# A change to a kernel

A Trainium2 kernel in raw Bass. Each change is traced through the code before it is run; then its result is given, and at the end why.

## The inputs

From the reference program:

~~~python
D_MODEL = 1024
BATCH = 1
SEQ = 2048
DEPTH = 1
GDN_HEADS = 4
GDN_DK = 128
GDN_DV = 128
CONV_K = 4
CHUNK = 64
ATTN_HEADS = 8
ATTN_DH = 64
DILATED_PAIRS = ((128, 1), (512, 4), (2048, 16))
QBLK = 128
NUM_BUCKETS = 32
REL_MAX_DIST = 2048
N_GROUPS = 4
EXPERTS_PER_GROUP = 8
N_EXPERTS = N_GROUPS * EXPERTS_PER_GROUP
TOP_K = 2
D_EXPERT = 256
MOE_BLK = 128
EPS = 1e-6
NEG_INF = -1e30
GDN_QK_W = GDN_HEADS * GDN_DK
GDN_V_W = GDN_HEADS * GDN_DV
ATTN_W = ATTN_HEADS * ATTN_DH
MIX_W = GDN_V_W + ATTN_W
GDN_CONV_W = 2 * GDN_QK_W + GDN_V_W
IN_COLS = GDN_CONV_W + GDN_V_W + 2 * GDN_HEADS + 3 * ATTN_W
kernel_name = "hybrid_gdn_dilated_attn_hmoe_block"
_drawn_inputs = setup_inputs
def setup_inputs(seed: int = 0) -> dict:
    key = jax.random.key(seed)
    ks = jax.random.split(key, 22)
    f32 = jnp.float32
    D = D_MODEL
    def nrm(k, shape, scale):
        return jax.random.normal(k, shape, f32) * scale
    dt = jnp.exp(jax.random.uniform(ks[8], (DEPTH, GDN_HEADS), f32, math.log(1e-3), math.log(1e-1)))
    return {
        "x": nrm(ks[0], (BATCH, SEQ, D), 1.0),
        "c": nrm(ks[1], (BATCH, D), 1.0),
        "w_ada": nrm(ks[2], (DEPTH, D, 6 * D), 0.5 * D ** -0.5),
        "b_ada": nrm(ks[3], (DEPTH, 6 * D), 0.02),
        "norm_mix": 1.0 + nrm(ks[4], (DEPTH, D), 0.02),
        "w_in": nrm(ks[5], (DEPTH, D, IN_COLS), D ** -0.5),
        "w_conv": nrm(ks[6], (DEPTH, CONV_K, GDN_CONV_W), CONV_K ** -0.5),
        "a_log": jnp.log(jax.random.uniform(ks[7], (DEPTH, GDN_HEADS), f32, 1.0, 16.0)),
        "dt_bias": dt + jnp.log(-jnp.expm1(-dt)),
        "gdn_norm": 1.0 + nrm(ks[9], (DEPTH, GDN_DV), 0.02),
        "attn_norm": 1.0 + nrm(ks[10], (DEPTH, ATTN_W), 0.02),
        "w_out": nrm(ks[11], (DEPTH, MIX_W, D), MIX_W ** -0.5),
        "rel_bias": nrm(ks[12], (NUM_BUCKETS, ATTN_HEADS), 0.5),
        "norm_ffn": 1.0 + nrm(ks[13], (DEPTH, D), 0.02),
        "w_router_group": nrm(ks[14], (DEPTH, D, N_GROUPS), D ** -0.5),
        "w_router_expert": nrm(ks[15], (DEPTH, D, N_EXPERTS), D ** -0.5),
        "w_gate": nrm(ks[16], (DEPTH, N_EXPERTS, D, D_EXPERT), D ** -0.5),
        "w_up": nrm(ks[17], (DEPTH, N_EXPERTS, D, D_EXPERT), D ** -0.5),
        "w_down": nrm(ks[18], (DEPTH, N_EXPERTS, D_EXPERT, D), D_EXPERT ** -0.5),
        "norm_final": 1.0 + nrm(ks[19], (D,), 0.02),
    }
def setup_inputs(seed=0):
    import zlib
    import numpy as np
    out = dict(_drawn_inputs(seed))
    spreads = {}
    factors = {'norm_mix': 3.374,
     'gdn_norm': 4.375,
     'attn_norm': 3.958,
     'norm_ffn': 2.683,
     'norm_final': 2.801}
    for name, (base, spread) in spreads.items():
        noise = np.random.default_rng([zlib.crc32(name.encode()), seed]).standard_normal(out[name].shape)
        drawn = base * np.exp(spread * noise) if base else spread * noise
        out[name] = __import__('jax').numpy.asarray(drawn.astype(out[name].dtype))
    for name, factor in factors.items():
        out[name] = (out[name] * factor).astype(out[name].dtype)
    return out
~~~

## The kernel

This version passes the check below. Parts that the changes do not touch are left out, as marked.

~~~python
import concourse.bass as bass
from concourse import mybir
from contextlib import ExitStack, contextmanager
F32 = mybir.dt.float32
I32 = mybir.dt.int32
U32 = mybir.dt.uint32
ALU = mybir.AluOpType
ACT = mybir.ActivationFunctionType
AX = mybir.AxisListType
P = 128
T = 2048
NT = T // P
# ... lines 13 to 15 left out
NEG = -1e30
BANK = 512
GH = 4
GW = GH * P
CONV = 4
NCONV = 3 * GH
AH = 8
DH = 64
AW = AH * DH
BR = ((1, 16), (4, 4), (16, 1))
NB = len(BR)
BIAS_W = 384
NE = 32
NG = 4
EG = NE // NG
# ... lines 31 to 38 left out
C_NI = C_FLIP + P
# ... lines 40 to 46 left out
def bucket_constants():
# ... lines 48 to 67 left out
    one = np.zeros((NE, NB, BIAS_W), np.float32)
    off = np.full((AH, NB, BIAS_W), NEG, np.float32)
    for n, (dil, _) in enumerate(BR):
# ... lines 71 to 79 left out
class Chain:
    def __init__(self, eng, sem):
        self.eng, self.sem, self.base, self.n = eng, sem, 0, 0
    def __call__(self, ins):
        self.n += 1
        ins.then_inc(self.sem, 1)
        self.eng.wait_ge(self.sem, self.base + self.n)
    @contextmanager
    def loop(self, times, per):
        start, self.n = self.base + self.n, 0
        with self.eng.Fori(0, times) as i:
            self.base = i * per + start
            yield i
            assert self.n == per, (self.n, per)
        self.base, self.n = start + times * per, 0
class Signal:
    def __init__(self, sem, step, credit):
        self.inc, self.step, self.credit = (sem, step), step, credit
    def n(self, n):
        return self.inc[0], n * self.step + self.credit * self.step
class Room:
# ... lines 101 to 109 left out
    def sb(self, name, shape, dt=F32):
        return self.ctx.enter_context(self.nc.sbuf_tensor(f"{self.tag}_{name}", shape, dt))
    def plain(self, name):
        self.sem_list.append(self.nc.alloc_semaphore(name=f"{self.tag}_{name}"))
        return self.sem_list[-1]
    def sig(self, name, step=1, credit=1):
        s = Signal(self.plain(name), step, credit)
        self.all.append(s)
        return s
    def sigs(self, name, n=2, step=1, credit=1):
        return [self.sig(f"{name}{k}", step, credit) for k in range(n)]
# ... lines 121 to 149 left out
        ps = m.ps
# ... lines 151 to 204 left out
def project_tokens(nc, m, a):
    with Room(nc, "pt") as R:
# ... lines 207 to 218 left out
        ps = m.ps
        gain, shift = m.mod[:, D:2 * D], m.mod[:, 0:D]
        with R.block() as block:
# ... lines 222 to 229 left out
            def _(dve):
# ... lines 231 to 236 left out
                def drain(i, ahead):
                    for b in range(2):
# ... lines 239 to 246 left out
                        nc.vector.tensor_copy(m.ba[:, bass.ds((2 * i + b) * 8, 8)], ps[:, 6, 0:8]).then_inc(*ba_kept[b].inc)
# ... lines 248 to 274 left out
            def _(act):
                with act.Fori(0, NT // 2) as i:
                    for b in range(2):
# ... lines 278 to 280 left out
                        nc.scalar.copy(ht[:, b, :, :].rearrange("p k n -> p (k n)"), ps[:, 2 * b:2 * b + 2, :].rearrange("p k n -> p (k n)")).then_inc(*ht_ready[b].inc)
# ... lines 282 to 292 left out
def project_channels(nc, m, a):
    HIST = CONV - 1
    with Room(nc, "pc") as R:
# ... lines 296 to 308 left out
        ps = m.ps
        RUNS = ((0, GH, True, True), (GH, GH // 2, True, False), (NCONV // 2, AW // P, False, False))
        with R.block() as block:
# ... lines 312 to 364 left out
            def _(act):
                act.wait_ge(*zeroed.n(2))
                for first, n, conv, norm in RUNS:
                    with act.Fori(first, first + n) as i:
                        for b in range(2):
# ... lines 370 to 375 left out
                            for g in range(4):
                                act.wait_ge(*mm_done[g].n(2 * i + b + 1))
                                nc.scalar.copy(dst[:, g * BANK:(g + 1) * BANK], ps[:, g, :]).then_inc(*mm_read[g].inc)
# ... lines 379 to 381 left out
                            if norm:
# ... lines 383 to 387 left out
                                nc.scalar.activation(rs[:, 0, :], ps[:, 4:8, :].rearrange("p g n -> p (g n)"), ACT.Sqrt, bias=eps[:, :]).then_inc(*std_ready[b].inc)
            @block.vector
            def _(dve):
# ... lines 391 to 395 left out
                for first, n, conv, norm in RUNS:
                    if not conv:
                        break
                    with link.loop(n, 2 * (3 + norm)) as j:
                        i = j + first
                        for b in range(2):
# ... lines 402 to 405 left out
                            for s in range(1, CONV):
                                ins = nc.vector.scalar_tensor_tensor(cv[:, b, :], pre[:, b, s:s + T], wc[:, bass.ds((2 * i + b) * CONV + s, 1)], cv[:, b, :], ALU.mult, ALU.add)
                                if s < CONV - 1:
                                    link(ins)
                            ins.then_inc(*cv_ready[b].inc)
# ... lines 411 to 414 left out
def deltanet_gates(nc, m, a):
    N = NT * GH
    with Room(nc, "gg") as R:
# ... lines 418 to 425 left out
        ps = m.ps
        ba = m.ba[:, :].rearrange("p (t n) -> p t n", n=8)
        last = ps[:, 1, 0:N]
        with R.block() as block:
# ... lines 430 to 447 left out
            def _(act):
# ... lines 449 to 454 left out
                nc.scalar.activation(t[:, 1, :, :], t[:, 0, :, :], ACT.Ln, bias=1.0).then_inc(*sp_ready.inc)
# ... lines 456 to 458 left out
                nc.scalar.activation(t[:, 2, :, :].rearrange("p t n -> p (t n)"), m.gsum[:, :], ACT.Exp).then_inc(*eg_ready.inc)
# ... lines 460 to 465 left out
def deltanet(nc, m, a):
    LEV = 7
    with Room(nc, "gd") as R:
# ... lines 469 to 481 left out
        ps = m.ps
        S = R.sigs
# ... lines 484 to 494 left out
        o_done, ds_done, s_ready, o_ready = S("o_done"), S("ds_done"), S("s_ready"), S("o_ready")
        osq_ready, std_ready, y_out_ready, out = S("osq_ready"), R.sig("std_ready"), S("y_out_ready"), S("out", 2, 16)
        rstd_ready = R.sig("rstd_ready")
        dve_self, pool_self = R.plain("dve_self"), R.plain("pool_self")
# ... lines 499 to 503 left out
        def hs(h):
            return slice(h * P, (h + 1) * P)
        with R.block() as block:
            @block.sync
            def _(sp):
                sp.dma_start(gain[:, :], row_bc(a["gdn_norm"], P)).then_inc(*gain_in.inc)
                def load_qkv(i):
                    for b in range(2):
                        sp.wait_ge(*qg_ready[b].n(i))
                        sp.wait_ge(*ks_done[b].n(i))
                        src = m.ch_d[0:NCONV, :, bass.ds((2 * i + b) * P, P)].rearrange("c p n -> p c n")
                        sp.dma_start(qkv[:, b, :, :], src).then_inc(*qkv_in[b].inc)
# ... lines 516 to 525 left out
                sp.dma_start(m.qk[:, :, :], m.ch_d[NCONV:m.NCH, :, :].rearrange("c p n -> p c n")).then_inc(*later_in.inc)
# ... lines 527 to 535 left out
            def _(pool):
                link = Chain(pool, pool_self)
                pool.wait_ge(*gain_in.n(1))
                def decays(i):
                    for b in range(2):
                        pool.wait_ge(*rows_done[b].n(i))
                        nc.gpsimd.tensor_tensor(h4(gu[:, b, :]), c4(C_UI), m.g[:, bass.ds(2 * i + b, 1), :].rearrange("p a h -> p (a h)").unsqueeze(2).to_broadcast([P, GH, P]), ALU.mult).then_inc(*gu_ready[b].inc)
# ... lines 543 to 548 left out
                def norm(i):
                    for b in range(2):
                        pool.wait_ge(*o_ready[b].n(i + 1))
# ... lines 552 to 565 left out
            def _(pe):
# ... lines 567 to 575 left out
                with pe.Fori(0, NT // 2) as i:
                    for b in range(2):
                        B = 4 * b
                        pe.wait_ge(*gu_ready[b].n(i + 1))
                        pe.wait_ge(*o_ready[b].n(i))
# ... lines 581 to 585 left out
                        for h in range(GH):
                            last = nc.tensor.transpose(ps[:, B + 3, hs(h)], k(b, h), m.ident)
                        last.then_inc(*kt_done[b].inc)
                    for b in range(2):
                        B = 4 * b
                        pe.wait_ge(*n_ready[b].n(i + 1))
                        for h in range(GH):
                            last = nc.tensor.transpose(ps[:, B + 1, hs(h)], yy[:, b, hs(h)], m.ident)
                        last.then_inc(*nt_done[b].inc)
                        pe.wait_ge(*kg_ready[b].n(i + 1))
                        for h in range(GH):
                            last = nc.tensor.transpose(ps[:, B + 3, hs(h)], qkv[:, b, 2 * GH + h, :], m.ident)
                        last.then_inc(*vt_done[b].inc)
                    for l in range(1, LEV):
                        for b in range(2):
                            B = 4 * b
# ... lines 602 to 608 left out
                        for b in range(2):
                            B = 4 * b
# ... lines 611 to 615 left out
                    for b in range(2):
                        B = 4 * b
# ... lines 618 to 630 left out
            def _(act):
                with act.Fori(0, NT // 2) as i:
                    for b in range(2):
                        B = 4 * b
# ... lines 635 to 637 left out
                        nc.scalar.activation(qg[:, b, :], ps[:, B, :], ACT.Exp).then_inc(*erow_ready[b].inc)
                        nc.scalar.activation(d1[:, b, :], d1[:, b, :], ACT.Exp, scale=-1.0).then_inc(*dec_ready[b].inc)
                        nc.scalar.activation(d2[:, b, :], d2[:, b, :], ACT.Exp).then_inc(*dec_ready[b].inc)
                        act.wait_ge(*kt_done[b].n(i + 1))
                        act.wait_ge(*ds_done[b].n(i))
                        for h in range(GH):
                            ins = nc.scalar.activation(kg[:, b, hs(h)], ps[:, B + 3, hs(h)], ACT.Copy, scale=m.kdec[:, bass.ds((2 * i + b) * GH + h, 1)])
                        ins.then_inc(*kg_ready[b].inc)
                    for b in range(2):
                        B = 4 * b
                        act.wait_ge(*nt_done[b].n(i + 1))
                        nc.scalar.copy(nt[:, b, :], ps[:, B + 1, :]).then_inc(*nt_ready[b].inc)
                        act.wait_ge(*vt_done[b].n(i + 1))
                        for h in range(GH):
                            ins = nc.scalar.activation(vb[:, b, hs(h)], ps[:, B + 3, hs(h)], ACT.Copy, scale=m.beta[:, bass.ds((2 * i + b) * GH + h, 1)])
                        ins.then_inc(*vb_ready[b].inc)
                    for b in range(2):
                        B = 4 * b
                        act.wait_ge(*u_done[b].n(i + 1))
                        nc.scalar.copy(u[:, b, :], ps[:, B + 2, :]).then_inc(*u_ready[b].inc)
                        act.wait_ge(*o_done[b].n(i + 1))
                        act.wait_ge(*out[b].n(i))
                        for h in range(GH):
                            ins = nc.scalar.activation(o2[:, b, hs(h)], ps[:, B, hs(h)], ACT.Square, scale=float(P) ** -0.5, accum_out=st[:, b, h:h + 1])
                        ins.then_inc(*osq_ready[b].inc)
                        nc.scalar.activation(o[:, b, :], ps[:, B, :], ACT.Copy, scale=float(P) ** -0.5).then_inc(*o_ready[b].inc)
                    for b in range(2):
                        act.wait_ge(*osq_ready[b].n(i + 1))
                    nc.scalar.activation(st[:, :, :], st[:, :, :], ACT.Sqrt, bias=eps[:, :], scale=1.0 / P).then_inc(*std_ready.inc)
            @block.vector
            def _(dve):
                link = Chain(dve, dve_self)
# ... lines 670 to 675 left out
                def pair_of_chunks(i, first):
                    def per_head(tab, h):
                        return tab[:, bass.ds(b * GH + 2 * GH * i + h, 1)]
                    for b in range(2):
                        B = 4 * b
# ... lines 681 to 683 left out
                        for h in range(GH):
                            nc.vector.scalar_tensor_tensor(d1[:, b, hs(h)], ps[:, B, hs(h)], per_head(m.gsum, h), m.cst[:, C_PS:C_PS + P], ALU.subtract, ALU.add)
                            ins = nc.vector.scalar_tensor_tensor(d2[:, b, hs(h)], ps[:, B, hs(h)], per_head(m.gsum, h), m.cst[:, C_NI:C_NI + P], ALU.subtract, ALU.add)
                        ins.then_inc(*dd_ready[b].inc)
                    if not first:
                        reciprocals(i - 1)
                    for b in range(2):
                        B = 4 * b
                        dve.wait_ge(*dec_ready[b].n(2 * i + 1))
                        dve.wait_ge(*kk_done[b].n(i + 1))
                        for h in range(GH):
                            ins = nc.vector.scalar_tensor_tensor(yy[:, b, hs(h)], ps[:, B + 1, hs(h)], per_head(m.beta, h), d1[:, b, hs(h)], ALU.mult, ALU.mult)
                        ins.then_inc(*n_ready[b].inc)
# ... lines 697 to 706 left out
                    for l in range(1, LEV):
                        for b in range(2):
                            B = 4 * b
                            dve.wait_ge(*y_done[b].n((LEV - 1) * i + l))
                            nc.vector.tensor_tensor(h4(yy[:, b, :]), ps[:, B, :].rearrange("p (h n) -> p h n", h=GH), c4(C_L + l * P), ALU.mult).then_inc(*y_ready[b].inc)
                        for b in range(2):
                            B = 4 * b
# ... lines 714 to 720 left out
                    for b in range(2):
                        B = 4 * b
                        dve.wait_ge(*ks_done[b].n(i + 1))
                        dve.wait_ge(*vb_ready[b].n(i + 1))
                        for h in range(GH):
                            ins = nc.vector.scalar_tensor_tensor(r[:, b, hs(h)], ps[:, B + 1, hs(h)], per_head(m.nbe, h), vb[:, b, hs(h)], ALU.mult, ALU.add)
                        ins.then_inc(*r_ready[b].inc)
                        dve.wait_ge(*ds_done[b].n(i + 1))
                        dve.wait_ge(*o_done[b].n(i + 1))
                        for h in range(GH):
                            ins = nc.vector.scalar_tensor_tensor(state[:, hs(h)], state[:, hs(h)], per_head(m.sdec, h), ps[:, B + 3, hs(h)], ALU.mult, ALU.add)
                        ins.then_inc(*s_ready[b].inc)
                        dve.wait_ge(*s_ready[b].n(i + 1))
                pair_of_chunks(0, True)
                with link.loop(NT // 2 - 1, 2 * 2) as i:
                    pair_of_chunks(i + 1, False)
                reciprocals(NT // 2 - 1)
def bias_tables(nc, m, a):
    with Room(nc, "bt") as R:
        rel = R.sb("rel", [NE, AH])
        hot = R.sb("hot", [NE, NB * BIAS_W])
        off = R.sb("off", [AH, NB * BIAS_W])
        rows = R.sb("rows", [AH, NB * BIAS_W])
        flip = R.sb("flip", [P, NB, AH, 2 * P])
        small_in, rows_out, flip_in = R.sig("small_in", 16), R.sig("rows_out", 16), R.sig("flip_in", 16)
        rows_done, rows_ready, done, read = R.sig("rows_done"), R.sig("rows_ready"), R.sig("done"), R.sig("read")
        ps = m.ps
        with R.block() as block:
            @block.sync
            def _(sp):
                sp.dma_start(rel[:, :], a["rel_bias"]).then_inc(*small_in.inc)
                sp.dma_start(hot[:, :], a["bucket_one"]).then_inc(*small_in.inc)
                sp.dma_start(off[:, :], a["bucket_off"]).then_inc(*small_in.inc)
                sp.wait_ge(*rows_ready.n(NB))
                sp.dma_start(m.bias_d, rows[:, :]).then_inc(*rows_out.inc)
                sp.wait_ge(*rows_out.n(1))
                for n in range(NB):
                    src = bass.AP(m.bias_d.tensor, n * BIAS_W, [[1, P], [NB * BIAS_W, AH], [1, 2 * P]])
                    sp.dma_start(flip[:, n, :, :], src).then_inc(*flip_in.inc)
            @block.tensor
            def _(pe):
                pe.wait_ge(*small_in.n(3))
                for n in range(NB):
                    nc.tensor.matmul(ps[0:AH, n, 0:BIAS_W], rel[:, :], hot[:, n * BIAS_W:(n + 1) * BIAS_W], start=True, stop=True).then_inc(*rows_done.inc)
                pe.wait_ge(*flip_in.n(NB))
                for n in range(NB):
                    pe.wait_ge(*read.n(n))
                    for h in range(0, AH, 2):
                        last = nc.tensor.matmul(ps[:, 4 + h // 2, :], m.cst[:, C_FLIP:C_FLIP + P], flip[:, n, h:h + 2, :].rearrange("p h k -> p (h k)"), start=True, stop=True)
                    last.then_inc(*done.inc)
            @block.vector
            def _(dve):
# ... lines 773 to 779 stand in the diff
def attention(nc, m, a):
    RUNS = (
        (0, 0, 1, (False,), lambda i, j: 0),
        (1, 0, NT // 2 - 1, (True, True), lambda i, j: i * (2 * P) + (1 + j) * P),
        (NT - 1, 0, 1, (True,), lambda i, j: (NT - 1) * P),
        (NT, 1, BR[1][0], (False, True, True, True), lambda i, j: i + j * BR[1][0] * P),
        (2 * NT, 2, BR[2][0] // 2, (False, False), lambda i, j: i * 2 + j),
    )
    STEPS = AH // 2
    UNITS = NB * NT
    def units(eng):
        prev = None
        for run in RUNS:
            times, types = run[2], run[3]
            for j in range(len(types)):
                yield (run, 0, j), prev
                prev = (run, 0, j)
            if times > 1:
                with eng.Fori(0, times - 1) as i:
                    prev = (run, i, len(types) - 1)
                    for j in range(len(types)):
                        yield (run, i + 1, j), prev
                        prev = (run, i + 1, j)
                prev = (run, times - 1, len(types) - 1)
        yield None, prev
    def numbers(unit):
        (u0, _, _, types, _), i, j = unit
        return (u0 + j) % 2, i * (len(types) // 2) + (u0 + j) // 2, i * (2 * len(types)) + 2 * (u0 + j)
    def first_key(unit):
        return 0 if unit[0][3][unit[2]] else P
# ... lines 810 to 830 stand in the diff
                for unit, prev in units(sp):
                    if unit:
                        b, n, n2 = numbers(unit)
                        branch, dil, first = place(unit)
# ... lines 835 to 848 stand in the diff
                for b in range(2):
# ... lines 850 to 855 stand in the diff
                        lo = first_key(unit)
# ... lines 857 to 876 stand in the diff
                    pe.wait_ge(*p_ready[e].n(c + 1))
# ... lines 878 to 884 stand in the diff
                    e, c = s % 2, n2 + s // 2
                    if s == 0:
                        pe.wait_ge(*v_in[b].n(n + 1))
                        pe.wait_ge(*o_ready[b].n(n))
# ... lines 889 to 898 stand in the diff
                            turn_p(prev, s + 1)
                        elif prev and unit:
                            turn_p(unit, 0)
                        if unit:
                            scores(unit, s)
                        if prev:
                            sums(prev, s)
                    if not prev:
                        turn_p(unit, 0)
# ... lines 908 to 952 stand in the diff
    return isinstance(t, int) and t == n
def after(b, q):
    return 1 - b, q + b
def before(b, q):
    return 1 - b, q - 1 + b
def steps(loop):
    yield 0, 0, 0
    yield 1, 1, 0
    with loop(NT // 2 - 2) as i:
        yield i * 2 + 2, 0, i + 1
        yield i * 2 + 3, 1, i + 1
    yield NT - 2, 0, NT // 2 - 1
    yield NT - 1, 1, NT // 2 - 1
def mix_out(nc, m, a):
    OW = AW + 2 * AH
    with Room(nc, "mo") as R:
        w = m.w_out
        wr = R.sb("wr", [P, KD, NG + NE])
        gain = R.sb("gain", [P, AW])
        eps = R.sb("eps", [P, 1])
        y = R.sb("y", [P, 2, 2 * GW])
        o = R.sb("o", [P, 2, NB, OW])
        x = R.sb("x", [P, 2, D])
        wt = R.sb("wt", [P, 2, NB, AH])
        ws = R.sb("ws", [P, 2, NB, AH])
        lo = R.sb("lo", [P, 2, AH])
        den = R.sb("den", [P, 2, AH])
        ss = R.sb("ss", [P, 2, 2])
        yt = R.sb("yt", [P, 2, KD, P])
        x2 = R.sb("x2", [P, 2, D])
        h = R.sb("h", [P, 2, D])
        ht = R.sb("ht", [P, 2, KD, P])
        junk = R.sb("junk", [P, D])
        ps = m.ps
        S = R.sigs
        w_in, eps_set = R.sig("w_in", 16), R.sig("eps_set")
        tile_in, x_in = S("tile_in", 2, 16), S("x_in", 2, 16)
        diff_ready, exp_ready, sum_ready, sq_ready, y_ready = S("diff_ready"), S("exp_ready"), S("sum_ready"), S("sq_ready"), S("y_ready")
# ... lines 991 to 994 left out
        dve_self, act_self = R.plain("dve_self"), R.plain("act_self")
        gate, gain2, shift2 = m.mod[:, 2 * D:3 * D], m.mod[:, 4 * D:5 * D], m.mod[:, 3 * D:4 * D]
        with R.block() as block:
            @block.sync
            def _(sp):
                sp.dma_start(gain[:, :], row_bc(a["attn_norm"], AW)).then_inc(*w_in.inc)
                sp.dma_start(wr[:, :, :], a["w_router"]).then_inc(*w_in.inc)
                def load_y(t, b, q):
                    sp.wait_ge(*yt_done[b].n(q))
                    sp.dma_start(y[:, b, 0:GW], one(m.y_d, t)).then_inc(*tile_in[b].inc)
                    src = m.o_d[:, bass.ds(t, 1), :, :].rearrange("n a p w -> p (n a) w")
                    sp.dma_start(o[:, b, :, :], src).then_inc(*tile_in[b].inc)
# ... lines 1007 to 1018 left out
            def _(pe):
                def transposes(src, bank, done):
                    for k in range(KD):
                        last = nc.tensor.transpose(ps[:, bank + k // 4, (k % 4) * P:(k % 4 + 1) * P], src[:, k * P:(k + 1) * P], m.ident)
# ... lines 1023 to 1057 left out
            def _(dve):
                link = Chain(dve, dve_self)
                nc.vector.memset(eps[:, :], EPS).then_inc(*eps_set.inc)
                dve.wait_ge(*w_in.n(2))
                def put_together(b, q):
                    low = o[:, b, :, AW:AW + AH]
                    dve.wait_ge(*tile_in[b].n(2 * q + 2))
                    link(nc.vector.tensor_tensor(lo[:, b, :], low[:, 0, :], low[:, 1, :], ALU.min))
                    link(nc.vector.tensor_tensor(lo[:, b, :], lo[:, b, :], low[:, 2, :], ALU.min))
                    nc.vector.tensor_tensor(wt[:, b, :, :], lo[:, b, :].unsqueeze(1).to_broadcast([P, NB, AH]), low, ALU.subtract).then_inc(*diff_ready[b].inc)
                    dve.wait_ge(*exp_ready[b].n(q + 1))
                    link(nc.vector.tensor_tensor(ws[:, b, :, :], wt[:, b, :, :], o[:, b, :, AW + AH:OW], ALU.mult))
                    link(nc.vector.tensor_reduce(den[:, b, :], ws[:, b, :, :].rearrange("p n h -> p h n"), AX.X, ALU.add))
                    link(nc.vector.reciprocal(den[:, b, :], den[:, b, :]))
                    link(nc.vector.tensor_tensor(wt[:, b, :, :], wt[:, b, :, :], den[:, b, :].unsqueeze(1).to_broadcast([P, NB, AH]), ALU.mult))
                    for n in range(NB):
                        on = o[:, b, n, 0:AW].rearrange("p (h d) -> p h d", h=AH)
                        ins = nc.vector.tensor_tensor(on, on, wt[:, b, n, :].unsqueeze(2).to_broadcast([P, AH, DH]), ALU.mult)
                    link(ins)
                    link(nc.vector.tensor_tensor(o[:, b, 0, 0:AW], o[:, b, 0, 0:AW], o[:, b, 1, 0:AW], ALU.add))
                    nc.vector.tensor_tensor(o[:, b, 0, 0:AW], o[:, b, 0, 0:AW], o[:, b, 2, 0:AW], ALU.add).then_inc(*sum_ready[b].inc)
                    dve.wait_ge(*sq_ready[b].n(q + 1))
                    link(nc.vector.reciprocal(ss[:, b, 0:1], ss[:, b, 0:1]))
                    nc.vector.scalar_tensor_tensor(y[:, b, GW:2 * GW], o[:, b, 0, 0:AW], ss[:, b, 0:1], gain[:, :], ALU.mult, ALU.mult).then_inc(*y_ready[b].inc)
# ... lines 1082 to 1108 left out
            def _(act):
                link = Chain(act, act_self)
                act.wait_ge(*eps_set.n(1))
                act.wait_ge(*w_in.n(2))
                def put_together(b, q):
                    act.wait_ge(*diff_ready[b].n(q + 1))
                    nc.scalar.activation(wt[:, b, :, :], wt[:, b, :, :], ACT.Exp).then_inc(*exp_ready[b].inc)
                    act.wait_ge(*sum_ready[b].n(q + 1))
                    link(nc.scalar.activation(junk[:, 0:AW], o[:, b, 0, 0:AW], ACT.Square, accum_out=ss[:, b, 0:1]))
                    nc.scalar.activation(ss[:, b, 0:1], ss[:, b, 0:1], ACT.Sqrt, bias=eps[:, :], scale=1.0 / AW).then_inc(*sq_ready[b].inc)
                def take_yt(b, q):
                    act.wait_ge(*yt_done[b].n(q + 1))
                    act.wait_ge(*w_done[b].n(q))
                    nc.scalar.copy(yt[:, b, :, :].rearrange("p k n -> p (k n)"), ps[:, 0:2, :].rearrange("p k n -> p (k n)")).then_inc(*yt_ready[b].inc)
                def take_ht(b, q):
                    act.wait_ge(*ht_done[b].n(q + 1))
                    act.wait_ge(*lg_done[b].n(q))
                    nc.scalar.copy(ht[:, b, :, :].rearrange("p k n -> p (k n)"), ps[:, 6:8, :].rearrange("p k n -> p (k n)")).then_inc(*ht_ready[b].inc)
                def take_logits(t, b, q):
                    act.wait_ge(*lg_done[b].n(q + 1))
                    nc.scalar.copy(m.lg[:, bass.ds(t * (NG + NE), NG + NE)], ps[:, 6, 0:NG + NE]).then_inc(*lg_ready[b].inc)
                def residual(t, b, q):
                    act.wait_ge(*x2_ready[b].n(q + 1))
                    link(nc.scalar.activation(junk[:, :], x2[:, b, :], ACT.Square, accum_out=ss[:, b, 1:2]))
                    nc.scalar.activation(ss[:, b, 1:2], ss[:, b, 1:2], ACT.Sqrt, bias=eps[:, :], scale=1.0 / D).then_inc(*xsq_ready[b].inc)
# ... lines 1134 to 1162 left out
def route(nc, m, a):
    LW = NG + NE
    BIG = 64.0
    with Room(nc, "ro") as R:
# ... lines 1167 to 1176 left out
        both = R.sb("both", [P, NT, NE])
# ... lines 1178 to 1188 left out
        first = R.sb("first", [P, NE + 1])
# ... lines 1190 to 1196 left out
        ps = m.ps
        dve_self = R.plain("dve_self")
        gsub_ready, gexp_ready, esub_ready, eexp_ready = R.sig("gsub_ready"), R.sig("gexp_ready"), R.sig("esub_ready"), R.sig("eexp_ready")
        both_ready, ranks_done, zero_set, zero_out, pos_ready = R.sig("both_ready"), R.sig("ranks_done"), R.sig("zero_set"), R.sig("zero_out", 16), R.sig("pos_ready")
        tok_out, tok_in = R.plain("tok_out"), R.sig("tok_in", 16)
        tok_all = R.sig("tok_all")
# ... lines 1203 to 1208 left out
        with R.block() as block:
# ... lines 1210 to 1217 left out
            def _(dve):
                link = Chain(dve, dve_self)
# ... lines 1220 to 1234 left out
                for g in range(NG):
                    ins = V.tensor_tensor(el[:, :, g * EG:(g + 1) * EG], lg[:, :, NG + g * EG:NG + (g + 1) * EG], gone[:, :, g:g + 1].to_broadcast([P, NT, EG]), ALU.add)
# ... lines 1237 to 1302 left out
            def _(act):
                act.wait_ge(*gsub_ready.n(1))
                nc.scalar.activation(eg[:, :, :], eg[:, :, :], ACT.Exp).then_inc(*gexp_ready.inc)
                act.wait_ge(*esub_ready.n(1))
                nc.scalar.activation(e2[:, :], e2[:, :], ACT.Exp).then_inc(*eexp_ready.inc)
            @block.tensor
            def _(pe):
                pe.wait_ge(*both_ready.n(1))
                rows = both[:, :, :].rearrange("p t e -> p (t e)")
                nc.tensor.matmul(ps[:, 0, :], m.cst[:, C_US:C_US + P], rows, start=True, stop=True)
                nc.tensor.matmul(ps[:, 1, :], m.ones, rows, start=True, stop=True).then_inc(*ranks_done.inc)
            @block.gpsimd
            def _(pool):
# ... lines 1316 to 1323 left out
                pool.sem_inc(*tok_all.inc)
def experts(nc, m, a):
    with Room(nc, "ex") as R:
# ... lines 1327 to 1336 left out
        ps = m.ps
        S = R.sigs
        idx_ready, xg_in, seen = S("idx_ready"), [R.plain("xg_in0"), R.plain("xg_in1")], R.plain("seen")
# ... lines 1340 to 1355 left out
        with R.block() as block:
            @block.sync
            def _(sp):
# ... lines 1359 to 1377 left out
                sp.sem_inc(seen_sp, 1)
            @block.gpsimd
            def _(pool):
                rows = m.h_d.rearrange("t p n -> (t p) n")
                for t, b, q, head, tail in blocks(pool):
                    pool.wait_ge(*xt_done[b].n(q))
                    pool.sem_inc(seen, 1)
                    pool.wait_ge(*idx_ready[b].n(q + 1))
                    pool.sem_inc(seen, 1)
                    pool.indirect_dma_start(out=xg[:, b, :], out_offset=None, in_=rows,
                                            in_offset=bass.IndirectOffsetOnAxis(ap=idx[:, b:b + 1].bitcast(U32), axis=0)).then_inc(xg_in[b], 16)
# ... lines 1389 to 1439 left out
            def _(act):
                def take_x(t, b, q):
# ... lines 1442 to 1444 left out
                    nc.scalar.copy(xt[:, b, :, :].rearrange("p k n -> p (k n)"), ps[:, 0:2, :].rearrange("p k n -> p (k n)")).then_inc(*xt_ready[b].inc)
# ... lines 1446 to 1449 left out
                for t, b, q, head, tail in blocks(act):
# ... lines 1451 to 1458 left out
                    nc.scalar.copy(hidt[:, b, :, :].rearrange("p k n -> p (k n)"), ps[:, 4, 0:DE]).then_inc(*ht_ready[b].inc)
# ... lines 1460 to 1462 left out
                for b in range(2):
                    act.wait_ge(*out[b].n(q + 1))
                    act.sem_inc(seen_act, 1)
            @block.vector
            def _(dve):
# ... lines 1468 to 1472 left out
                def take_idx(t, b):
                    nc.vector.tensor_copy(idx[:, b:b + 1], m.slot_tok[:, bass.ds(t, 1)]).then_inc(*idx_ready[b].inc)
# ... lines 1475 to 1487 left out
def finish(nc, m, a):
    NBUF = 4
    with Room(nc, "fi") as R:
# ... lines 1491 to 1498 left out
        def S(name, step=1):
            return R.sigs(name, NBUF, step)
        gain_in, eps_set = R.sig("gain_in", 16), R.sig("eps_set")
        x_in, yg_in, seen = S("x_in", 16), [R.plain(f"yg_in{b}") for b in range(NBUF)], R.plain("seen")
        idx_ready, scaled, sum_ready, sq_ready, o_ready, out = S("idx_ready"), S("scaled"), S("sum_ready"), S("sq_ready"), S("o_ready"), S("out", 16)
        dve_self, act_self = R.plain("dve_self"), R.plain("act_self")
        N = NT // NBUF
        with R.block() as block:
# ... lines 1507 to 1514 left out
            def _(pool):
                rows = m.ys_d.rearrange("t p n -> (t p) n")
# ... lines 1517 to 1571 left out
def attention_part(nc, m, a):
    with nc.sbuf_tensor("bias", [P, NB, AH, 2 * P], F32) as m.bias:
# ... lines 1574 to 1576 left out
def block_kernel(nc, a, out):
# ... lines 1578 to 1580 left out
    with ExitStack() as ctx:
        def sb(name, shape, dt=F32):
            return ctx.enter_context(nc.sbuf_tensor(name, shape, dt))
# ... lines 1584 to 1600 left out
        m.ps = ctx.enter_context(nc.psum_tensor("ps", [P, 8, BANK], F32))
        m.ident, m.ones = m.cst[:, C_ID:C_ID + P], m.cst[:, C_ONE:C_ONE + P]
# ... lines 1603 to 1616 left out
        with ExitStack() as middle:
            m.qk = middle.enter_context(nc.sbuf_tensor("qk", [P, 2 * AW // P, T], F32))
# ... lines 1619 to 1662 left out
~~~

## The check

Each version is built for the chip and then run in the instruction-level simulator with its race detector on. The run must end, and the outputs must be finite and agree with the reference within bounds. A version can fail by a data race, a semaphore race, a deadlock, NaN or inf, wrong values, a read of memory that it has not written, or a refusal by the build. The simulator fills memory that was never written with NaN and refuses most reads of bytes that still belong to an earlier tile. The race detector takes semaphore waits and drains, with what follows from them, as order. Queue order serves between TensorE's matmuls and transposes, except in the row-tile case below; on another engine it does not order a compute instruction's write after an earlier compute instruction's read, whatever the distance. It also counts as data races, when nothing orders them, two engines on one PSUM bank and 32-partition quadrant, reads included; two matmuls from different row tiles of one tiling mode into one bank and quadrant; and two Pool instructions in which different Q7 cores both read or both write the same 16 partitions, the cores being counted from each operand's start partition. A wait on an engine's compute instruction covers its earlier compute instructions. Most reads of SBUF or PSUM bytes last written under another tensor's name are refused, padding included.

## Change 1, to the kernel above

~~~diff
--- before.py
+++ after.py
@@ -773,7 +773,7 @@
                 for n in range(NB):
                     dve.wait_ge(*rows_done.n(n + 1))
                     s = slice(n * BIAS_W, (n + 1) * BIAS_W)
-                    nc.vector.tensor_tensor(rows[:, s], ps[0:AH, n, 0:BIAS_W], off[:, s], ALU.add).then_inc(*rows_ready.inc)
+                    nc.vector.scalar_tensor_tensor(rows[:, s], ps[0:AH, n, 0:BIAS_W], DH ** 0.5, off[:, s], ALU.mult, ALU.add).then_inc(*rows_ready.inc)
                 for n in range(NB):
                     dve.wait_ge(*done.n(n + 1))
                     nc.vector.tensor_copy(m.bias[:, n, :, :].rearrange("p h k -> p (h k)"), ps[:, 4:8, :].rearrange("p b n -> p (b n)")).then_inc(*read.inc)
@@ -810,21 +810,34 @@
     def place(unit):
         (_, branch, _, _, first), i, j = unit
         return branch, BR[branch][0], first(i, j)
+    VW = AW + DH
+    OW = AW + 2 * AH
+    BIG = 3.0e38
     with Room(nc, "at") as R:
         qk = m.qk
         qb = R.sb("qb", [P, 2, STEPS, P])
-        kb = R.sb("kb", [P, 2, STEPS, 2 * P])
-        v = R.sb("v", [P, 2, 2, AW])
+        kz = R.sb("kz", [P, 2, STEPS, 2, 2 * P])
+        v = R.sb("v", [P, 2, 2, VW])
         p = R.sb("p", [P, STEPS, 2, 2 * P])
         pt = R.sb("pt", [P, 2, 2, 2, P])
-        low = R.sb("low", [P, 2, 2 * AH])
-        o = R.sb("o", [P, 2, AW + 2 * AH])
+        o = R.sb("o", [P, 2, OW])
         ps = m.ps
         later_in = R.sig("later_in", 16)
         v_in, out = R.sigs("v_in", 2, 16), R.sigs("out", 2, 16)
-        q_ready, k_ready, o_ready = R.sigs("q_ready"), R.sigs("k_ready"), R.sigs("o_ready")
-        s_done, s_read, max_ready, p_ready = R.sigs("s_done", credit=3), R.sigs("s_read"), R.sigs("max_ready"), R.sigs("p_ready")
+        v_padded = R.sig("v_padded")
+        pool_self = R.plain("pool_self")
+        q_ready, k0_ready, k1_ready, o_ready = R.sigs("q_ready"), R.sigs("k0_ready"), R.sigs("k1_ready"), R.sigs("o_ready")
+        seen_dve = R.plain("seen_dve")
+        s_done, s_read, p_ready = R.sigs("s_done", credit=3), R.sigs("s_read", step=2), R.sigs("p_ready")
         pt_done, pt_ready, pv_done = R.sigs("pt_done", credit=2), R.sigs("pt_ready"), R.sigs("pv_done", credit=3)
+        def stats(b, at):
+            return o[:, b, AW + at:AW + at + 1]
+        def take_pt(eng, copy, unit, s):
+            b, n, n2 = numbers(unit)
+            e, c, k = s % 2, n2 + s // 2, first_key(unit) // P
+            eng.wait_ge(*pt_done[e].n(c + 1))
+            eng.wait_ge(*pv_done[e].n(c))
+            copy(pt[:, e, :, k:, :], ps[:, 2 + e, :].rearrange("p (h k n) -> p h k n", h=2, k=2)[:, :, k:, :]).then_inc(*pt_ready[e].inc)
         with R.block() as block:
             @block.sync
             def _(sp):
@@ -835,14 +848,13 @@
                         sp.wait_ge(*pv_done[1].n(n2 - 2))
                         if first_key(unit) == 0:
                             src = bass.AP(m.v_d.tensor, (first - P * dil) * AW, [[dil * AW, P], [P * dil * AW, 2], [1, AW]])
-                            sp.dma_start(v[:, b, :, :], src).then_inc(*v_in[b].inc)
+                            sp.dma_start(v[:, b, :, 0:AW], src).then_inc(*v_in[b].inc)
                         else:
                             src = bass.AP(m.v_d.tensor, first * AW, [[dil * AW, P], [1, AW]])
-                            sp.dma_start(v[:, b, 1, :], src).then_inc(*v_in[b].inc)
+                            sp.dma_start(v[:, b, 1, 0:AW], src).then_inc(*v_in[b].inc)
                     if prev:
                         b, n, n2 = numbers(prev)
                         branch, dil, first = place(prev)
-                        OW = AW + 2 * AH
                         sp.wait_ge(*o_ready[b].n(n + 1))
                         dst = bass.AP(m.o_d.tensor, branch * T * OW + first * OW, [[dil * OW, P], [1, OW]])
                         sp.dma_start(dst, o[:, b, :]).then_inc(*out[b].inc)
@@ -850,6 +862,11 @@
                     sp.wait_ge(*out[b].n(UNITS // 2))
             @block.gpsimd
             def _(pool):
+                link = Chain(pool, pool_self)
+                link(nc.gpsimd.memset(kz[DH:P, :, :, 0, :].rearrange("p b s k -> p (b s) k"), 0.0))
+                link(nc.gpsimd.memset(kz[0:DH, :, :, 1, :].rearrange("p b s k -> p (b s) k"), 0.0))
+                nc.gpsimd.memset(v[:, :, :, AW:VW], 0.0).then_inc(*v_padded.inc)
+                pool.wait_ge(*v_padded.n(1))
                 for unit, prev in units(pool):
                     if unit:
                         b, n, n2 = numbers(unit)
@@ -857,20 +874,23 @@
                         branch, dil, first = place(unit)
                         pool.wait_ge(*s_done[1].n(n2 - 2))
                         nc.gpsimd.tensor_copy(qb[:, b, :, :], qk[:, 0:STEPS, bass.DynSlice(first, P, step=dil)]).then_inc(*q_ready[b].inc)
-                        nc.gpsimd.tensor_copy(kb[:, b, :, lo:], qk[:, STEPS:, bass.DynSlice(first - (P - lo) * dil, 2 * P - lo, step=dil)]).then_inc(*k_ready[b].inc)
+                        keys = bass.DynSlice(first - (P - lo) * dil, 2 * P - lo, step=dil)
+                        pool.wait_ge(*q_ready[b].n(n + 1))
+                        nc.gpsimd.tensor_copy(kz[0:DH, b, :, 0, lo:], qk[0:DH, STEPS:, keys]).then_inc(*k0_ready[b].inc)
+                        pool.wait_ge(*k0_ready[b].n(n + 1))
+                        nc.gpsimd.tensor_copy(kz[DH:P, b, :, 1, lo:], qk[DH:P, STEPS:, keys]).then_inc(*k1_ready[b].inc)
+                        pool.wait_ge(*k1_ready[b].n(n + 1))
             @block.tensor
             def _(pe):
                 def scores(unit, s):
                     b, n, n2 = numbers(unit)
-                    lo = first_key(unit)
+                    lo, e = first_key(unit), s % 2
                     if s == 0:
                         pe.wait_ge(*q_ready[b].n(n + 1))
-                        pe.wait_ge(*k_ready[b].n(n + 1))
-                    pe.wait_ge(*s_read[s % 2].n(n2 + s // 2))
-                    for h in range(2):
-                        r = slice(h * DH, (h + 1) * DH)
-                        last = nc.tensor.matmul(ps[:, 2 * (s % 2) + h, lo:2 * P], qb[r, b, s, :], kb[r, b, s, lo:], start=True, stop=True)
-                    last.then_inc(*s_done[s % 2].inc)
+                        pe.wait_ge(*k1_ready[b].n(n + 1))
+                    pe.wait_ge(*s_read[e].n(n2 + s // 2))
+                    to = ps[:, e, :].rearrange("p (h k) -> p h k", h=2)
+                    nc.tensor.matmul(to[:, :, lo:], qb[:, b, s, :], kz[:, b, s, :, lo:], start=True, stop=True).then_inc(*s_done[e].inc)
                 def turn_p(unit, s):
                     b, n, n2 = numbers(unit)
                     e, c = s % 2, n2 + s // 2
@@ -878,7 +898,7 @@
                     pe.wait_ge(*pt_ready[e].n(c))
                     for h in range(2):
                         for k in range(first_key(unit) // P, 2):
-                            last = nc.tensor.transpose(ps[:, 4 + e, (h * 2 + k) * P:(h * 2 + k + 1) * P], p[:, s, h, k * P:(k + 1) * P], m.ident)
+                            last = nc.tensor.transpose(ps[:, 2 + e, (h * 2 + k) * P:(h * 2 + k + 1) * P], p[:, s, h, k * P:(k + 1) * P], m.ident)
                     last.then_inc(*pt_done[e].inc)
                 def sums(unit, s):
                     b, n, n2 = numbers(unit)
@@ -889,10 +909,12 @@
                     pe.wait_ge(*pt_ready[e].n(c + 1))
                     k0 = first_key(unit) // P
                     for h in range(2):
+                        at = 2 * s + h
+                        to = ps[:, 4 + 2 * b + at // 4, (at % 4) * DH:(at % 4 + 2) * DH]
                         for k in range(k0, 2):
-                            w = slice((2 * s + h) * DH, (2 * s + h + 1) * DH)
-                            last = nc.tensor.matmul(ps[:, 6 + b, w], pt[:, e, h, k, :], v[:, b, k, w], start=(k == k0), stop=(k == 1))
+                            last = nc.tensor.matmul(to, pt[:, e, h, k, :], v[:, b, k, at * DH:(at + 2) * DH], start=(k == k0), stop=(k == 1))
                     last.then_inc(*pv_done[e].inc)
+                pe.wait_ge(*v_padded.n(1))
                 for unit, prev in units(pe):
                     for s in range(STEPS):
                         if prev and s + 1 < STEPS:
@@ -908,45 +930,42 @@
             @block.vector
             def _(dve):
                 for unit, prev in units(dve):
-                    if unit:
-                        b, n, n2 = numbers(unit)
-                        lo = first_key(unit)
-                        for s in range(STEPS):
+                    for s in range(STEPS):
+                        if s % 2 == 0 and prev:
+                            take_pt(dve, nc.vector.tensor_copy, prev, s + 1)
+                        if unit:
+                            b, n, n2 = numbers(unit)
+                            lo = first_key(unit)
                             e, c = s % 2, n2 + s // 2
+                            if s == 0:
+                                dve.wait_ge(*out[b].n(n))
                             dve.wait_ge(*s_done[e].n(c + 1))
                             dve.wait_ge(*pt_done[e].n(c - 1))
-                            nc.vector.scalar_tensor_tensor(p[:, s, :, lo:], ps[:, 2 * e:2 * e + 2, lo:2 * P], DH ** -0.5, m.bias[:, unit[0][1], 2 * s:2 * s + 2, lo:], ALU.mult, ALU.add).then_inc(*s_read[e].inc)
-                            dve.wait_ge(*s_read[e].n(c + 1))
-                            nc.vector.tensor_reduce(low[:, b, 2 * s:2 * s + 2], p[:, s, :, lo:], AX.X, ALU.max, negate=True).then_inc(*max_ready[e].inc)
+                            dve.sem_inc(seen_dve, 1)
+                            for h in range(2):
+                                at = 2 * s + h
+                                nc.vector.tensor_tensor_reduce(p[:, s, h, lo:], ps[:, e, h * 2 * P + lo:(h + 1) * 2 * P], m.bias[:, unit[0][1], at, lo:], -(DH ** -0.5), BIG, ALU.add, ALU.min, stats(b, at)).then_inc(s_read[e].inc[0], 1)
                     if prev:
                         b, n, n2 = numbers(prev)
                         dve.wait_ge(*pv_done[1].n(n2 + 2))
                         dve.wait_ge(*p_ready[1].n(n2 + 2))
-                        dve.wait_ge(*out[b].n(n))
-                        nc.vector.tensor_copy(o[:, b, AW:], low[:, b, :])
-                        nc.vector.tensor_copy(o[:, b, 0:AW], ps[:, 6 + b, :]).then_inc(*o_ready[b].inc)
+                        nc.vector.tensor_copy(o[:, b, 0:AW].rearrange("p (g n) -> p g n", g=2), ps[:, 4 + 2 * b:6 + 2 * b, 0:AW // 2]).then_inc(*o_ready[b].inc)
             @block.scalar
             def _(act):
-                def take_pt(unit, s):
-                    b, n, n2 = numbers(unit)
-                    e, c, k = s % 2, n2 + s // 2, first_key(unit) // P
-                    act.wait_ge(*pt_done[e].n(c + 1))
-                    act.wait_ge(*pv_done[e].n(c))
-                    nc.scalar.copy(pt[:, e, :, k:, :], ps[:, 4 + e, :].rearrange("p (h k n) -> p h k n", h=2, k=2)[:, :, k:, :]).then_inc(*pt_ready[e].inc)
                 act.dma_start(m.w_out[:, :, :], a["w_out"]).then_inc(*later_in.inc)
                 for unit, prev in units(act):
                     for s in range(STEPS):
-                        if s >= 2 and unit:
-                            take_pt(unit, s - 2)
-                        elif s < 2 and prev:
-                            take_pt(prev, s + 2)
+                        if s == 3 and unit:
+                            take_pt(act, nc.scalar.copy, unit, 0)
+                        elif s == 1 and prev:
+                            take_pt(act, nc.scalar.copy, prev, 2)
                         if unit:
                             b, n, n2 = numbers(unit)
                             e, c, lo = s % 2, n2 + s // 2, first_key(unit)
-                            act.wait_ge(*max_ready[e].n(c + 1))
+                            act.wait_ge(*s_read[e].n(c + 1))
                             for h in range(2):
                                 at = 2 * s + h
-                                ins = nc.scalar.activation(p[:, s, h, lo:], p[:, s, h, lo:], ACT.Exp, bias=low[:, b, at:at + 1], accum_out=low[:, b, at + AH:at + AH + 1])
+                                ins = nc.scalar.activation(p[:, s, h, lo:], p[:, s, h, lo:], ACT.Exp, bias=stats(b, at), scale=-1.0, accum_out=stats(b, at + AH))
                             ins.then_inc(*p_ready[e].inc)
                 act.wait_ge(*later_in.n(1))
 def is_tile(t, n):
~~~

### Trace

1. Hunks in order.
 - Bias rows: `tensor_tensor` becomes `scalar_tensor_tensor` with `DH ** 0.5`; touches `rows`, PSUM banks 0 to 2.
 - Buffers: `kb` to `kz` (two head planes), `v` widened to VW = 576, `low` dropped with its cells moved into `o[:, b, AW:]`.
 - Semaphores: `k_ready` splits into k0/k1, `max_ready` goes, `s_read` gets step 2, `v_padded`, `seen_dve` and `pool_self` are new.
 - SP: v loads go to columns 0:AW.
 - Pool: three memsets, three waited copies.
 - PE: one score matmul into bank e; transposes into bank 2+e; sums 128 columns wide into banks 4+2b, 5+2b.
 - DVE: fused add/min-reduce, odd-step `take_pt`, two-bank copy to `o`.
 - ACT: even-step `take_pt`, Exp with `scale=-1.0`.

2. Bias arithmetic. The row is now 8·bias + off. DVE forms (ps + 8·bias + off)·(−1/8) = −(score/8 + bias + off/8), taking `tensor_tensor_reduce` as (in0 op0 in1)·scale with an op1 fold seeded by BIG. A masked cell gives about +1.25e29, below BIG = 3.0e38, so the min is −max over real keys. Exp computes exp(−p + stat) = exp(value − max), and masked cells give 0. The stat is −max, the sign that `negate=True` gave `low`; `mix_out` reads `AW:AW + AH` and `AW + AH:OW`, which are at and at+AH. Values agree. The Trainium skill does not describe this instruction's fields; the argument order shown fits that meaning. One input is PSUM and one SBUF, which the PSUM page allows (at most one tensor input from PSUM on VectorE).

3. Is every byte of `kz` that PE reads defined? The first memset zeroes partitions 64:128 of plane 0, the second 0:64 of plane 1, for both b and all s. The copies fill 0:64 of plane 0 and 64:128 of plane 1 at `lo:`. Unit 0 has lo = 128 and the matmul reads `kz[:, b, s, :, lo:]`, so the unfilled left half is not read. The product over 128 partitions is head 2s in columns 0:256 and head 2s+1 in 256:512, exactly one 2 KiB bank.

4. Pool core overlap. An operand starting at partition 64 puts core 0 on partitions 64–79, where core 4 works for a full-height operand. Memset 1 to memset 2 to memset 3 are separated by `link` waits, then `pool.wait_ge(*v_padded.n(1))`. In the loop, qb, plane 0 and plane 1 are separated by waits on q_ready, k0_ready and k1_ready, and the last wait stands before the next unit's copy. Every neighbouring pair has a wait. The GPSIMD page asks for just such a semaphore between cores.

5. `kz` and `qb` reuse. `s_done[1].n(n2 - 2)` with credit 3: for unit 2, n2 = 4, value 5, so two real completions, the second being unit 0's step 3. Unit 0 used the same b. PE's earlier matmuls are covered. PE waits q_ready and k1_ready(n+1), and k1 follows Pool's wait on k0. Closed on both sides.

6. `s_read` counting. Each step increments twice by 1; n(c+1) = 2(c+1)+2, so ACT waits for both halves of step c. PE's `s_read[e].n(n2 + s // 2)`: unit 0, s=2 gives n(1) = 4, credit 2 plus two reads of step 0. Unit 1, s=0 has n2=2, value 6, four reads. The last unit, index 47, has n2 = 94; s=3 gives n(95) = 192, which 95 earlier steps at two each plus 2 supply. Credit setup is in unseen Room lines, but step 16 signals use it too.

7. Can the wide sums spoil neighbours? Head at writes columns (at%4)·64 to +128 of its bank; its second 64 columns are v of the next head under the wrong weights. Head at+1 then starts with `start=True`, clears the bank's bits without clearing data, and overwrites those columns; its k=1 matmul accumulates only on its own columns. Head at is already finished, and PE writes in order. Head 3 leaves rubbish in 256:320 of bank 4+2b; the copy reads `0:AW // 2` = 0:256. Head 7 reads v columns 448:576, and 512:576 are zeroed and waited for by `pe.wait_ge(*v_padded.n(1))`. The DMA stays within 0:AW, so it leaves the pad alone.

8. Bank sharing. Banks 0,1: PE scores against DVE reads, guarded by s_done and s_read. Bank 2 is copied only by ACT (steps 0, 2), bank 3 only by DVE (steps 1, 3); `turn_p` waits `pt_ready[e].n(c)`. Banks 4,5 and 6,7 alternate by b; `sums` at s=0 waits `o_ready[b].n(n)`. The copy increments of each pt_ready semaphore therefore come from one engine.

9. Does moving odd copies to DVE close a cycle? Unit 0: scores 0 to 3 proceed as DVE drains; PE then issues turn_p(0,0), needing Exp of step 0. ACT at s=3 waits for that transpose before Exp of step 3; turn_p does not need step 3, so it moves.
 Iteration u: PE runs turn_p(u−1,1), scores(u,0), sums(u−1,0), turn_p(u−1,2), scores(u,1), sums(u−1,1), turn_p(u−1,3), scores(u,2), sums(u−1,2), turn_p(u,0), scores(u,3), sums(u−1,3). DVE's first wait, turn_p(u−1,1), is PE's first work and depends on Exp from iteration u−1. DVE's s=2 copy needs turn_p(u−1,3), whose predecessors need DVE's s=0 copy, ACT's earlier step 0 copy and DVE's step u−1 reads. sums(u−1,2) needs ACT's s=1 copy, preceded by Exp(u,0) alone. The DVE tail waits sums(u−1,3), which needs DVE reads of step 1 and the s=2 copy. No backward edge.
 The last trip, unit None: PE does turn_p 1, 2, 3 and sums; DVE takes 1 and 3, ACT takes 2, and step 0 was taken in the trip before. Complete.

10. Overwrites of `p` and `pt`. DVE waits `pt_done[e].n(c - 1)`: unit u−1's transpose of the same slot is count c−1. For s=1 that transpose precedes scores(u,1) in PE order. `pt` reuse waits `pv_done[e].n(c)`, credit 3, which is c completed sums. Both close.

11. `o` now holds the stats. DVE writes them after `out[b].n(n)` at s=0, so the store of unit u−2 has landed; ACT's sums come after s_read, hence after that wait too. The store waits o_ready(n+1), whose copy follows `p_ready[1].n(n2 + 2)`, ACT's last Exp, and DVE's own earlier stat writes. Unit u−2's copy was issued at the end of iteration u−1, so the new early wait is met. All 528 columns are written before the store.

12. Space: kz adds 8192 B over kb, v adds 1024, low frees 128, net about 8.9 KiB. The printed residents (bias 24, qk 64, this room about 45, w_out 32 and mod 24 if all live, KiB) come to about 189; the constants are in omitted lines, so the total cannot be formed, though 208 KiB leaves room.

13. Forecast. No ordering gap or value error turned up. The riskiest access is Pool's copy into `kz[DH:P]` beside full-height copies, closed by `pool.wait_ge(*q_ready[b].n(n + 1))` before it and `pool.wait_ge(*k1_ready[b].n(n + 1))` after it; the stats in `o` are closed by `dve.wait_ge(*out[b].n(n))`. Remaining doubt is the builder's handling of `tensor_tensor_reduce` and the unseen space total. A pass is expected.

Verdict before the run: it passes the check (chance of passing: 79 in 100).

### Result

The version passed the check.

## Why change 1 passed

A near version failed with a data race:

~~~text
RaceCondition: Serialization hazard (Pool instruction with Q7 core 4 reading SBUF partitions 64-79 then Pool instruction with Q7 core 0 reading SBUF partitions 64-79): the earlier instruction is Pool instruction #89 and engine Pool is only synchronized with Pool instructions through #87 when the current instruction issues; two Q7 cores both reading, or both writing, the same 16 SBUF partitions at the same time can corrupt data and hang the Pool engine (seen on trn2 hardware). Make the Pool engine wait for the earlier instruction's completion before it issues the current one.
Earlier instruction:
[cut]
~~~

From that version to this one (the hunks that bear on the fault; one other is left out):

~~~diff
--- before.py
+++ after.py
@@ -827,5 +827,6 @@
         v_padded = R.sig("v_padded")
         pool_self = R.plain("pool_self")
-        q_ready, k_ready, o_ready = R.sigs("q_ready"), R.sigs("k_ready", step=2), R.sigs("o_ready")
+        q_ready, k0_ready, k1_ready, o_ready = R.sigs("q_ready"), R.sigs("k0_ready"), R.sigs("k1_ready"), R.sigs("o_ready")
+        seen_dve = R.plain("seen_dve")
         s_done, s_read, p_ready = R.sigs("s_done", credit=3), R.sigs("s_read", step=2), R.sigs("p_ready")
         pt_done, pt_ready, pv_done = R.sigs("pt_done", credit=2), R.sigs("pt_ready"), R.sigs("pv_done", credit=3)
@@ -866,4 +867,5 @@
                 link(nc.gpsimd.memset(kz[0:DH, :, :, 1, :].rearrange("p b s k -> p (b s) k"), 0.0))
                 nc.gpsimd.memset(v[:, :, :, AW:VW], 0.0).then_inc(*v_padded.inc)
+                pool.wait_ge(*v_padded.n(1))
                 for unit, prev in units(pool):
                     if unit:
@@ -873,7 +875,10 @@
                         pool.wait_ge(*s_done[1].n(n2 - 2))
                         nc.gpsimd.tensor_copy(qb[:, b, :, :], qk[:, 0:STEPS, bass.DynSlice(first, P, step=dil)]).then_inc(*q_ready[b].inc)
-                        for h in range(2):
-                            r = slice(h * DH, (h + 1) * DH)
-                            nc.gpsimd.tensor_copy(kz[r, b, :, h, lo:], qk[r, STEPS:, bass.DynSlice(first - (P - lo) * dil, 2 * P - lo, step=dil)]).then_inc(k_ready[b].inc[0], 1)
+                        keys = bass.DynSlice(first - (P - lo) * dil, 2 * P - lo, step=dil)
+                        pool.wait_ge(*q_ready[b].n(n + 1))
+                        nc.gpsimd.tensor_copy(kz[0:DH, b, :, 0, lo:], qk[0:DH, STEPS:, keys]).then_inc(*k0_ready[b].inc)
+                        pool.wait_ge(*k0_ready[b].n(n + 1))
+                        nc.gpsimd.tensor_copy(kz[DH:P, b, :, 1, lo:], qk[DH:P, STEPS:, keys]).then_inc(*k1_ready[b].inc)
+                        pool.wait_ge(*k1_ready[b].n(n + 1))
             @block.tensor
             def _(pe):
@@ -883,5 +888,5 @@
                     if s == 0:
                         pe.wait_ge(*q_ready[b].n(n + 1))
-                        pe.wait_ge(*k_ready[b].n(n + 1))
+                        pe.wait_ge(*k1_ready[b].n(n + 1))
                     pe.wait_ge(*s_read[e].n(n2 + s // 2))
                     to = ps[:, e, :].rearrange("p (h k) -> p h k", h=2)
~~~

The weakest place is the Pool sequence that fills `kz`. By the check's rule, a Pool operand's Q7 cores count from its start partition, so the copy from `qk[DH:P, STEPS:, keys]` makes core 0 read partitions 64-79, where core 4 works for a full-height operand such as the `qb` copy's `qk[:, 0:STEPS, ...]`.

In this version each neighbour is fenced: `pool.wait_ge(*q_ready[b].n(n + 1))` after the `qb` copy, `pool.wait_ge(*k0_ready[b].n(n + 1))` between the planes, `pool.wait_ge(*k1_ready[b].n(n + 1))` before the next unit's full-height copy.

The near version issued the `qb` copy and both halves in `for h in range(2)` with increments but no Pool wait between them. Its message names core 4 reading partitions 64-79 and then core 0 reading them, with Pool synchronized only through #87 while the earlier instruction is #89. That pair is the `qb` copy (#89), the only Pool read of full height in this room, and the `kz[DH:P]` copy; the wait on `q_ready` is enough to order it. The rule comes from the check and the message; the GPSIMD page says that consecutive Pool instructions are no barrier between cores, and asks for a wait where one reads what a different core wrote. The reverse pair, a `kz[DH:P]` copy and the next unit's `qb` copy, is closed by the `k1_ready` wait; its failure is not run.

The trace in hindsight. The forecast was right. Step 4 decided it: it counted cores from the operand's start and found a wait between each neighbouring pair, which is what the near version lacked.

Step 6's figure, "192, which 95 earlier steps at two each plus 2 supply", is right. The last unit has n2 = 94, so its s=3 step waits n(95) = 95·2 + 2 = 192; 95 steps give 190 and the credit 2, so the count holds. Step 4's last sentence claims too much: the GPSIMD page asks for its wait where an instruction reads what a different core wrote, while the pair in the message only reads. 

Step 2 rested on a guessed argument order for `tensor_tensor_reduce`, steps 6 and 12 on left-out lines. The pass settles the operand order, the build's acceptance and the space in the simulator; on a chip they are not run.

To carry over. When a change splits Pool work into operands starting at different partitions, count the Q7 cores from each operand's start and check for a completion wait or a drain between every pair whose different cores both read, or both write, the same 16 partitions, across loop trips too.
